# A change to a kernel

A Trainium2 kernel in raw Bass. Each change is traced through the code before it is run; then its result is given, and at the end why.

## The inputs

From the reference program:

~~~python
D_MODEL = 1024
BATCH = 1
SEQ = 512
DEPTH = 1
GRID_W = 64
HEAD_DIM = 64
N_HEADS_DIL = 8
N_HEADS_NA = 8
WIDTH_DIL = N_HEADS_DIL * HEAD_DIM
WIDTH_NA = N_HEADS_NA * HEAD_DIM
DIL_PATTERNS = ((128, 1), (512, 4), (2048, 16))
QUERY_BLOCK = 64
NA_ROWS_MAX = 8
NA_COLS = 16
T5_BUCKETS = 32
T5_MAX_DISTANCE = 1024
D_FF = 2816
CONV_WIDTH = 3
RMS_EPS = 1e-6
IN_SPLITS = (WIDTH_DIL, WIDTH_DIL, WIDTH_DIL, WIDTH_NA, WIDTH_NA, WIDTH_NA, D_MODEL, D_MODEL)
IN_COLS = sum(IN_SPLITS)
DEPTH_2 = 2
CTX_LEN = 256
N_BRANCH = 3
BRANCH_W = 1024
Q_BLOCK = 128
EPS = 1e-6
ROPE_BASE = 10000.0
NEG_INF = -1e30
MLA_HEADS = 8
MLA_NOPE = 64
MLA_ROPE = 32
MLA_V = 128
MLA_Q_RANK = 384
MLA_KV_RANK = 256
DIFF_HEADS = 8
DIFF_HD = 64
DIFF_V = 2 * DIFF_HD
SWA_HEADS = 16
SWA_KV_HEADS = 4
SWA_GROUP = SWA_HEADS // SWA_KV_HEADS
SWA_HD = 64
WINDOW = 128
D_IN = sum(IN_SPLITS_2)
_drawn_inputs = setup_inputs
def setup_inputs(seed=0):
    out = dict(first_inputs(seed))
    for name, value in second_inputs(seed + 1).items():
        if name != "x":
            out[name + "_2"] = value
    return out
def setup_inputs(seed=0):
    import zlib
    import numpy as np
    out = dict(_drawn_inputs(seed))
    spreads = {}
    factors = {'g_mix': 8.0,
     'g_ffn': 3.898,
     'conv_b': 8.0,
     'g_final': 2.714,
     'b_mod_2': 5.188,
     'norm_g_2': 5.635,
     'mla_q_norm_2': 8.0,
     'mla_kv_norm_2': 8.0,
     'diff_lq1_2': 2.911,
     'diff_lk1_2': 8.0,
     'diff_lk2_2': 6.283,
     'diff_subln_2': 8.0,
     'swa_sink_2': 8.0,
     'final_norm_2': 2.865}
    for name, (base, spread) in spreads.items():
        noise = np.random.default_rng([zlib.crc32(name.encode()), seed]).standard_normal(out[name].shape)
        drawn = base * np.exp(spread * noise) if base else spread * noise
        out[name] = __import__('jax').numpy.asarray(drawn.astype(out[name].dtype))
    for name, factor in factors.items():
        out[name] = (out[name] * factor).astype(out[name].dtype)
    return out
~~~

## The kernel

This version passes the check below. Parts that the changes do not touch are left out, as marked.

~~~python
import math
from contextlib import ExitStack
import numpy as np
import concourse.bass as bass
from concourse import mybir
F32 = mybir.dt.float32
F32R = mybir.dt.float32r
ACT = mybir.ActivationFunctionType
ALU = mybir.AluOpType
AXX = mybir.AxisListType.X
D = 1024
NK = D // 128
LAT = 512
CTX = 256
TOK = LAT + CTX
# ... lines 16 to 70 left out
class Stage:
    def __init__(self, kind, **kw):
        self.kind = kind
        self.p = kw
        self.base = {}
    def __getitem__(self, key):
        return self.p.get(key)
    def at(self, base):
        self.base = dict(base)
        return self
def evacs(s):
    return s["chunks"] if s["name"] in TWIN else s["subs"] * s["chunks"] // 2
TWIN = ("dil", "na", "swa",)
BOTH_FIRST = ("dil", "na", "diff", "swa",)
SCALED_LAST = ("swa",)
def plan():
# ... lines 87 to 92 left out
    for l in range(2):
# ... lines 94 to 99 left out
        st += [Stage("merge", name="merge", r=0, subs=1, ctx=cq, l=l)]
        st += [Stage("units", name="diff", n=8, nh=4, nn=0, subs=1, items=2 * ni, chunks=nc, unroll=1, **com)]
        st += [Stage("merge", name="merge", r=1, subs=1, ctx=cq, l=l)]
        st += [Stage("swapre", **com)]
        st += [Stage("units", name="swa", n=8, nh=2, nn=0, subs=1, items=2 * ni, chunks=nc, unroll=1, **com)]
        st += [Stage("merge", name="merge", r=2, subs=1, ctx=cq, l=l)]
        st += [Stage("out", name="layer", ctx=cq, l=l)]
    st += [Stage("norm", what="final", nk=8, size=D, ctx=False), Stage("store")]
    now = {}
# ... lines 109 to 115 stand in the diff
    now["y"] = 1
    for i, s in enumerate(st):
        s.base = dict(now)
# ... lines 119 to 125 stand in the diff
                add(s, ctx_in=32, x_t=4)
            if s["what"] in ("h1", "h2", "layer"):
                add(s, scaled=8, high=8, low_row=8)
        elif k == "mod":
            add(s, mod_copy=4, mod_sum=4)
        elif k == "units":
            n, subs = s["n"], s["subs"]
            add(s, h=n * s["nh"], n=n * s["nn"], scores=n * subs * s["items"], maxed=n * subs * s["items"],
                exped=n * subs * s["items"], normed=n * subs * (1 if s["name"] in SCALED_LAST else s["items"]), rl_mm=n * (s["name"] in SCALED_LAST), transposed=n * subs * s["chunks"] * (2 if s["name"] in TWIN else 1),
# ... lines 135 to 175 left out
def program(nc, w, out, scratch_t5, scratch_na, rows_t5, rows_na):
    stages, totals = plan()
    ctx = ExitStack()
    with ctx:
        def sb(name, shape, dt=F32):
            return ctx.enter_context(nc.sbuf_tensor(name, shape, dt))
# ... lines 182 to 206 left out
        PP = sb("probs", [128, 5120])
# ... lines 208 to 210 left out
        ones = sb("ones", [128, 128])
# ... lines 212 to 219 left out
        AC = sb("norm_scale", [128, 6, NK])
        GS = sb("subln", [128, 2])
        NLAM = sb("neg_lambda", [128, 2])
        LT = sb("lambda_parts", [128, 4])
        SK = sb("sink", [128, 2, 16])
        NSK = sb("neg_sink", [128, 2, 16])
        REL = sb("rel_bias_and_one", [33, 8])
# ... lines 227 to 233 stand in the diff
        MX = sb("row_max", [128, 16])
        PS = ctx.enter_context(nc.psum_tensor("ps", [128, 4096], F32))
        def bank(b, n=512, lo=0):
            return PS[:, 512 * b + lo:512 * b + lo + n]
        SQ = PP[:, 0:2 * TOK].rearrange("p (s t) -> p s t", s=2)
        RS = PP[:, 2 * TOK:3 * TOK]
# ... lines 240 to 242 left out
        EB = PP[:, 4 * TOK + 2 * CTX:4 * TOK + 2 * CTX + 2 * TOK].rearrange("p (s t) -> p s t", s=2)
# ... lines 244 to 256 left out
        def sem(name):
            return ctx.enter_context(nc.semaphore(name))
        S = {k: sem("s_" + k) for k in totals if k not in ("h", "n")}
# ... lines 260 to 294 left out
        def cnt(s, key, t, per, off):
            return t * per + (s.base[key] + off)
# ... lines 297 to 303 left out
        def load_split(sp, s, t, per, off, parts):
# ... lines 305 to 307 left out
            for dst, src in parts:
                sp.dma_start(WRAW[:, k, dst[0], dst[1]], src).then_inc(s_raw[k], 16)
        def cols(wv, c0, n=128, at=0):
            return [((slice(4 * a, 4 * a + 4), slice(at, at + n)), wv[:, 4 * a:4 * a + 4, bass.ds(c0, n)]) for a in (1, 0)]
        def load_plain(sp, s, t, per, off, parts):
# ... lines 313 to 315 left out
            for dst, src in parts:
                sp.dma_start(WN[:, k, dst[0]:dst[0] + dst[1]].rearrange("p (k m) -> p k m", k=dst[2]), src).then_inc(s_plain[k], 16)
# ... lines 318 to 320 left out
        def sp_setup(sp, s):
            def rows(dst0, tile, src):
# ... lines 323 to 366 left out
        def sp_stage(sp, s):
# ... lines 368 to 392 left out
                    def body(t, u, i):
                        load_plain(sp, s, t, 2, u, [((0, 288, 3), wuq[l][:, :, bass.ds(i * 96, 96)]),
                                                    ((288, 384, 2), wukv[l][:, :, bass.ds(i * 192, 192)])])
                        load_split(sp, s, t, 2, u, cols(win2[l], i * 128 + C_Z))
                    repeat(sp, 8, 2, body)
                elif name == "diff":
                    def body(t, u, i):
                        for j, c in enumerate((C_DQ, C_DK, C_DV, C_Z + 1024)):
                            load_split(sp, s, t, 4, j, cols(win2[l], i * 128 + c))
                    repeat(sp, 8, 1, body)
                else:
                    def body(t, u, i):
                        load_split(sp, s, t, 2, 1, cols(win2[l], i * 128 + C_Z + 2048))
                        load_split(sp, s, t, 2, 2, cols(win2[l], i * 128 + (C_SQ + 128)))
# ... lines 407 to 411 left out
                    def body(t, u, i):
                        for j in range(2):
                            if not (isinstance(i, int) and i + j == 0):
                                load_split(sp, s, t, 4, 2 * j, cols(win1, i * 128 + (3072 + 1024 * j)))
                            load_split(sp, s, t, 4, 2 * j + 1, [((slice(2 * a, 2 * a + 2), slice(0, 128)), (wbd, wbn)[j][:, 2 * a:2 * a + 2, bass.ds(i * 128, 128)])
                                                                for a in (1, 0)])
# ... lines 418 to 421 left out
                    def body(t, u, i):
                        load_split(sp, s, t, 4, 2 * u, cols(win2[l], i * 128 + (C_GM + 1024 * s["r"])))
                        load_split(sp, s, t, 4, 2 * u + 1, cols(wb2[l][s["r"]], i * 128))
# ... lines 425 to 435 left out
            elif k == "down":
                for b in range(22):
                    hf, kb = b % 2, b // 2
# ... lines 439 to 449 left out
        def act_high(act, s, t, per, off, nk=NK):
            k = raw_slot(s, t, per, off)
            g = s.base["h"] + off + (t * per if isinstance(t, int) else 2)
            if s["h_end"] is not None and isinstance(t, int) and g >= s["h_end"]:
                return
            act.wait_ge(s_raw[k], half(s, "h", t, per, off) * 32 + 32)
            if g >= 2:
                act.wait_ge(s_h, cnt(s, "h", t, per, off - 1))
            act.activation(WR[:, k, 0:nk], WRAW[:, k, 0:nk], ACT.Copy).then_inc(s_high, 1)
        def dve_low(dve, s, t, per, off, nk=NK):
            k = raw_slot(s, t, per, off)
            g = s.base["h"] + off + (t * per if isinstance(t, int) else 2)
            if s["h_end"] is not None and isinstance(t, int) and g >= s["h_end"]:
                return
            dve.wait_ge(s_high, cnt(s, "h", t, per, off + 1))
            nc.vector.tensor_tensor(WL[:, k, 0:nk], WRAW[:, k, 0:nk], WR[:, k, 0:nk].bitcast(F32), ALU.subtract).then_inc(s_low, 1)
        def mm(*a, **kw):
            return nc.tensor.matmul(*a, **kw)
        def split_steps(pe, s, t, per, off, m, groups, high=HR, low=HL, k0=0, nk=NK, ready=None, since=0):
# ... lines 469 to 522 left out
        def mod_block(pe, s, t, per, off, c, b, at=0):
# ... lines 524 to 526 left out
        def act_mod(act, s, t, per, off, b, at=0):
# ... lines 528 to 544 left out
        def near(j, qt):
            at = 2304 * j + (0, 512, 1152, 1792)[qt]
            return PP[:, at:at + 640]
        def items_of(s, i, sub):
# ... lines 549 to 573 left out
            rows = {"mla": [slice(0, 96)], "diff": [slice(0, 64), slice(64, 128)]}[name]
# ... lines 575 to 633 left out
        def pe_scores(pe, s, t, u, i, sub, side, n_side):
# ... lines 635 to 638 left out
            for group in range(n // size):
# ... lines 640 to 653 left out
                for it, b in here if masks else ():
                    for f, (ml, which) in enumerate(masks):
                        last = mm(PS[:, b + ml:b + ml + 128], IDR[:, :], MASK[which][:, :], start=False, stop=f == len(masks) - 1,
                                  skip_group_check=True)
# ... lines 658 to 661 left out
        def act_exps(act, s, t, u, i, sub, splits, after=lambda idx: None):
            n, per = s["items"], s["unroll"] * s["subs"] * s["items"]
            for idx, it in enumerate(items_of(s, i, sub)):
# ... lines 665 to 670 left out
                src = it["dst"] if s["first"] else PS[:, b + it["lo"]:b + it["hi"]]
# ... lines 672 to 677 left out
        def dve_softmax(dve, s, t, u, i, sub, splits, after=lambda idx: None):
# ... lines 679 to 681 left out
            def maxima(idx):
# ... lines 683 to 685 left out
                src = PS[:, b + it["lo"]:b + it["hi"]]
                if s["first"]:
                    v.tensor_tensor_reduce(out=it["dst"], in0=src, in1=it["bias"], scale=1.0, scalar=-3.0e38, op0=ALU.add, op1=ALU.max,
                                           accum_out=MX[:, idx:idx + 1])
                    v.drain()
                    v.tensor_scalar(NM[:, idx:idx + 1], MX[:, idx:idx + 1], -1.0, None, ALU.mult).then_inc(S["maxed"], 1)
# ... lines 692 to 697 left out
                    v.tensor_reduce(NM[:, idx:idx + 1], src, AXX, ALU.max, negate=True).then_inc(S["maxed"], 1)
# ... lines 699 to 711 left out
                    v.tensor_scalar(it["dst"], it["dst"], RL[:, one], None, ALU.mult).then_inc(S["normed"], 1)
# ... lines 713 to 751 left out
        def spread(s, qts):
            heads, m = (2, 64) if s["name"] in TWIN else (1, 128)
            for qt in qts:
                for j in range(heads):
                    idx = heads * qt + j
                    dst = 4 * 512 + 128 * qt if qt < 4 else 7 * 512 + 256 + 128 * (qt - 4)
                    last = mm(PS[64 * j:64 * j + m, dst:dst + 128], RL[:, idx:idx + 1].to_broadcast([128, m]), ident[:, :], start=True, stop=True,
                              skip_group_check=True)
# ... lines 760 to 836 left out
        def evac_twin(eng, s, t, u, i, j, after=lambda c: None):
            n, per = s["chunks"], s["unroll"]
            chs = chunks_of(s, i, 0)
            for c in range(n):
                eng.wait_ge(S["transposed"], cnt(s, "transposed", t, per * 2 * n, 2 * u * n + 2 * c + j + 1))
                src, dst = turned(s, c, j, 128 * len(chs[c][j][0]))
# ... lines 843 to 847 left out
        def evac_pt(eng, s, t, u, i, sub, which, after=None):
# ... lines 849 to 860 left out
        def evac_cols(s, b, dst, cq, rows=slice(0, 128)):
# ... lines 862 to 898 left out
                    pe_rows_two(pe, s, 3, (tgroups(0, False), tgroups(2, False)), "low_row")
# ... lines 900 to 906 left out
        def side_plan(s):
# ... lines 908 to 911 left out
            at = min([g for g in range(s["items"] // size) if done_by(s, q + k + v, g) >= q] + [s["items"]])
# ... lines 913 to 916 left out
        def pe_rope(pe, s, t, u, name):
            ui = s["unroll"]
            rows = 96 if name == "mla" else 128
# ... lines 920 to 973 left out
        def act_proj_qk(act, s, t, u, i, first=False):
# ... lines 975 to 1004 left out
        def act_qk_high(act, s, t, u, i):
# ... lines 1006 to 1010 left out
            rows = slice(0, 96) if name == "mla" else slice(0, 128)
# ... lines 1012 to 1017 left out
        def dve_qk_low(dve, s, t, u, i):
# ... lines 1019 to 1027 left out
            rows = slice(0, 96) if name == "mla" else slice(0, 128)
# ... lines 1029 to 1041 left out
            v.tensor_tensor(x, x, tmp, ALU.add).then_inc(S["roped"], 1)
            v.drain()
        def dve_proj_qk(dve, s, t, u, i, first=False):
# ... lines 1045 to 1064 left out
        def act_proj_v(act, s, t, u, i, first=False):
# ... lines 1066 to 1075 left out
        def dve_proj_v(dve, s, t, u, i, first=False):
# ... lines 1077 to 1086 left out
            nc.vector.tensor_copy(VB[:, 0:nt, 0:128], PS[:, 0:128 * nt].rearrange("p (a d) -> p a d", d=128)).then_inc(S["v_ev"], 1)
# ... lines 1088 to 1114 left out
        def dve_output(dve, s, t, u, i, sub):
# ... lines 1116 to 1145 left out
            for lo, n, b in groups:
                src = EB[:, 0, lo:lo + n] if name == "diff" else PS[r, 512 * b:512 * b + n]
# ... lines 1148 to 1305 left out
        def load_bias(act, s, i):
            if s["name"] == "dil":
                src = bass.AP(tensor=scratch_t5.tensor, offset=scratch_t5.offset + 2 * i * 131072 + 128,
                              ap=[[1023, 128], [131072, 2], [1, 896]])
                act.dma_start(BT[:, :, :], src).then_inc(S["bias"], 16)
            else:
                for j in range(2):
                    for hf in range(2):
                        off = scratch_na.offset + (2 * i + j) * 64 * 1920 + (1 - hf) * 128 + 63
                        src = bass.AP(tensor=scratch_na.tensor, offset=off, ap=[[1919, 64], [128, 14], [1, 64]])
# ... lines 1316 to 1414 left out
        def dve_units(dve, s):
# ... lines 1416 to 1479 left out
            if name == "na":
# ... lines 1481 to 1483 left out
                nc.vector.drain()
                norm_scale(nc.vector, 1, 32, 0, V_GFFN)
        def norm_source(s, kc):
            what = s["what"]
# ... lines 1488 to 1498 left out
        def pe_rows(pe, s):
            pe.wait_ge(S["ctx_in"], s.base["ctx_in"] + 32)
            for j in range(4):
                for e in range(2):
                    for a in range(2):
# ... lines 1504 to 1511 stand in the diff
            c = w["ctx_2"][0].rearrange("(a p) d -> p a d", p=128)
            for a in range(2):
                act.dma_start(SQ_ROWS[:, a, :], c[:, a, :]).then_inc(S["ctx_in"], 16)
        def tiles_of(ctx):
            return 6 if ctx else 4
        def norm_bank(s):
# ... lines 1518 to 1528 stand in the diff
                last = mm(ps, rows[:, tt:tt + 1].to_broadcast([128, 128]), ident[:, :], start=True, stop=True, skip_group_check=True)
            return last
# ... lines 1531 to 1552 stand in the diff
                    act.wait_ge(S["fin"], s.base["fin"] - 8 + kc + 1)
# ... lines 1554 to 1560 stand in the diff
            if s["what"] == "h1":
                act_high(act, Stage("first", h_end=None).at(s.base), 0, 0, 1)
            if s["what"] in ("h1", "h2", "layer"):
                for kc in range(nk):
                    act.wait_ge(S["scaled"], s.base["scaled"] + kc + 1)
                    for x, lo, n, a, b in norm_source(s, kc):
                        last = act.activation(HR[:, kc, lo:lo + n], TU[:, kc % 2, lo:lo + n], ACT.Identity, bias=b)
                    last.then_inc(S["high"], 1)
# ... lines 1569 to 1582 stand in the diff
            dve.wait_ge(S["spread"], s.base["spread"] + 1)
            def low(kc):
                dve.wait_ge(S["high"], s.base["high"] + kc + 1)
                for x, lo, n, a, b in norm_source(s, kc):
                    last = v.scalar_tensor_tensor(out=HL[:, kc, lo:lo + n], in0=TU[:, kc % 2, lo:lo + n], scalar=b,
                                           in1=HR[:, kc, lo:lo + n].bitcast(F32), op0=ALU.add, op1=ALU.subtract)
                last.then_inc(S["low_row"], 1)
                v.drain()
            for kc in range(s["nk"]):
# ... lines 1592 to 1594 left out
                if s["what"] == "gfinal":
                    last.then_inc(S["fin"], 1)
                if split:
                    last.then_inc(S["scaled"], 1)
# ... lines 1599 to 1609 left out
        def pe_latent(pe, s, g):
            for kc in LROWS[g]:
                pe.wait_ge(S["lat_sq"], s.base["lat_sq"] + kc + 1)
# ... lines 1613 to 1615 left out
            last.then_inc(S["lat_ss"], 1)
        def pe_latent_spread(pe, s, g, base):
            pe.wait_ge(S["lat_ri"], base + g + 1)
            pe_spread(4 + 2 * g, LT2[:, g, :], g == 1 or s["cq"]).then_inc(S["lat_sp"], 1)
        def act_square(act, s, j):
            act.wait_ge(S["mm_ev"], s.base["mm_ev"] + 8 + j + 1)
            n = TOK if j >= 3 or s["cq"] else LAT
            act.activation(LSQ[:, j, 0:n], M[:, j, 0:n], ACT.Square).then_inc(S["lat_sq"], 1)
        def act_latent(act, s, g):
            act.wait_ge(S["lat_ss"], s.base["lat_ss"] + g + 1)
            nt = latent_tiles(s, g)
            sums = bank(5 + 2 * g, 2 * nt, 256).rearrange("p (a e) -> p a e", e=2)
            act.activation(LT2[:, g, 0:nt], sums[:, :, 0], ACT.Sqrt, scale=1.0 / (128 * len(LROWS[g])), bias=EPSB[:, :]).then_inc(S["lat_rs"], 1)
        def dve_latent_inverse(dve, s, g):
            nt = latent_tiles(s, g)
            dve.wait_ge(S["lat_rs"], s.base["lat_rs"] + g + 1)
            nc.vector.reciprocal(LT2[:, g, 0:nt], LT2[:, g, 0:nt]).then_inc(S["lat_ri"], 1)
        def dve_latent(dve, s, g):
            v = nc.vector
            dve.wait_ge(S["lat_sp"], s.base["lat_sp"] + g + 1)
            for kc in LROWS[g]:
                at = (V_QN + 3 * s["l"] + kc) if g == 0 else (V_KVN + 2 * s["l"] + kc - 3)
# ... lines 1638 to 1640 left out
            last.then_inc(S["lat_n"], 1)
            v.drain()
        def pe_stage(pe, s):
            k, l = s.kind, s["l"]
            if k == "setup":
# ... lines 1646 to 1654 left out
                for kc in range(NK):
                    if kc >= 4:
                        pe.wait_ge(S["mm_ev"], kc - 3)
                    for a in range(4):
                        last = nc.tensor.transpose(bank(4 + kc % 4, 128, 128 * a), XROWS[a][:, 128 * kc:128 * kc + 128], ident[:, :])
                    last.then_inc(S["x_t"], 1)
            elif k == "mod":
# ... lines 1662 to 1668 left out
                for g in range(4):
                    pe.wait_ge(s_wmod[g], 16)
                    mod_parts(bank(4 + g), lambda kc: WMOD[:, g, kc, :], 0).then_inc(s_mod, 1)
# ... lines 1672 to 1678 left out
            elif k == "merge":
                subs = s["subs"]
                nk = 4 if subs == 2 else 8
                def body(t, u, i):
                    for j in range(subs):
                        off = u * subs + j
                        gb = j if subs == 2 else 0
                        if s.base["tanh"] + off > 0 or not isinstance(t, int):
                            pe.wait_ge(S["tanh"], cnt(s, "tanh", t, 2, off if subs == 2 else u))
                        pe_split(pe, s, t, 4, 2 * off, 128, tgroups(gb, s["ctx"]))
                        if s.base["merged"] + off > 0:
                            pe.wait_ge(S["merged"], cnt(s, "merged", t, 2, off))
                        pe_split(pe, s, t, 4, 2 * off + 1, 128, tgroups(2 + gb, s["ctx"]), high=YH, low=YL, k0=4 * gb, nk=nk,
                                 ready="y_high" if isinstance(i, int) and i == 0 else None)
                body(0, 0, 0)
                if subs == 1:
                    body(0, 1, 1)
                with pe.Fori(1, 8 // (2 // subs)) as t:
                    for u in range(2 // subs):
                        body(t, u, t * (2 // subs) + u)
# ... lines 1699 to 1723 stand in the diff
                def body(t, u, i):
                    for j in range(2):
                        if not (isinstance(i, int) and i < 2):
                            pe.wait_ge(S["up_ev"], cnt(s, "up_ev", t, 4, 2 * u + j - 3))
                        if isinstance(i, int) and i + j == 0:
                            pe_rows_two(pe, s, 4, (tgroups(0, False), tgroups(1, False)), "low_row")
                        elif not (isinstance(i, int) and i == 0):
                            pe_split(pe, s, t, 4, 2 * u + j, 128, tgroups(2 * u + j, False))
                        if not (isinstance(i, int) and i + j == 0):
                            mod_total(pe, s, t, 4, 2 * u + j - 1, PS[:, bass.ds(i * 4 + (7 * 512 + 2 * j - 2), 2)])
                        mod_block(pe, s, t, 4, 2 * u + j, 1, 6)
# ... lines 1735 to 1740 left out
            elif k == "down":
                for b in range(22):
                    hf, kb = b % 2, b // 2
# ... lines 1744 to 1746 left out
                    for m in range(4):
                        for a in range(2):
                            trio = [(WR[:, k, 4 * a + m], f_high(kb)[:, a]), (WR[:, k, 4 * a + m], f_low(kb)[:, a]), (WL[:, k, 4 * a + m], f_high(kb)[:, a])]
                            for e, (x, y) in enumerate(trio):
                                last = mm(bank(4 * hf + m), x, y, start=kb == 0 and a == 0 and e == 0, stop=kb == 10 and a == 1 and e == 2,
                                          skip_group_check=True)
                    last.then_inc(s_h, 1)
            elif k == "pre":
                pe_rows_two(pe, s, 0, (tgroups(0, s["cq"]), tgroups(2, s["cq"])), "low_row")
                for j in range(2, 6):
                    pe.wait_ge(S["mm_ev"], s.base["mm_ev"] + 8 + j - 1)
# ... lines 1758 to 1763 left out
                pe.wait_ge(S["mm_ev"], s.base["mm_ev"] + 8 + 6)
                mm(bank(2)[0:96, :], TAB["rot_mla"][:, :], Q[0:96, 0:LAT], start=True, stop=True).then_inc(S["rope_mm"], 1)
                pe_latent(pe, s, 1)
            elif k == "swapre":
                for j in range(4):
                    if j >= 2:
                        pe.wait_ge(S["mm_ev"], s.base["mm_ev"] + 8 + j - 1)
                        pe.wait_ge(S["k_out"], s.base["k_out"] + j - 1)
                    pe_split(pe, s, 0, 0, j, 128, tgroups(2 * (j % 2), True))
                for g in range(4):
                    if g == 0:
                        pe.wait_ge(S["mm_ev"], s.base["mm_ev"] + 8 + 4)
                    mm(bank(4 + g), TAB["rot_hd"][:, :], KB[:, g, 0:LAT], start=True, stop=True).then_inc(S["rope_mm"], 1)
                for e in range(2):
# ... lines 1778 to 1780 left out
                    last.then_inc(S["vt_mm"], 1)
            elif k == "store":
                for kc in range(8):
                    a, hf = kc // 2, kc % 2
                    for e in range(4):
                        last = nc.tensor.transpose(bank(kc, 128, 128 * e), XT[:, 4 * hf + e, 128 * a:128 * a + 128], ident[:, :])
                    last.then_inc(S["x_t"], 1)
        YT = (QH, QL, KH, KL)
        SQ_ROWS = PP[:, 4 * TOK:4 * TOK + 2 * D].rearrange("p (a d) -> p a d", a=2)
        def act_stage(act, s):
# ... lines 1791 to 1800 left out
            elif k == "mod":
                for g in range(4):
# ... lines 1803 to 1806 left out
                    act.activation(MPS[:, g % 2, :], bank(4 + g), ACT.Copy).then_inc(S["mod_copy"], 1)
# ... lines 1808 to 1811 left out
            elif k == "merge":
# ... lines 1813 to 1816 left out
                def body(t, u, i):
                    for j in range(subs):
                        off = u * subs + j
                        act_high(act, s, t, 4, 2 * off + 1, 4 if subs == 2 else 8)
                        if isinstance(i, int) and i + j == 0:
                            for kc in range(NK):
                                act.wait_ge(S["y_low"], s.base["y_low"] + kc + 1)
                                act.activation(YH[:, kc, 0:nn], YT[kc % 4][:, 0:nn].bitcast(F32), ACT.Copy).then_inc(S["y_high"], 1)
                        act.wait_ge(s_h, cnt(s, "h", t, 4, 2 * off + 1))
                        if s.base["merged"] + off >= 2 or not isinstance(t, int):
                            act.wait_ge(S["merged"], cnt(s, "merged", t, 2, off - 1))
                        for d, p in evac_cols(s, j if subs == 2 else 0, SQ[:, off % 2, :], s["ctx"]):
                            last = act.activation(d, p, ACT.Tanh, scale=0.5)
                        last.then_inc(S["tanh"], 1)
                        act_high(act, s, t, 4, 2 * off + 2)
                body(0, 0, 0)
                if subs == 1:
                    body(0, 1, 1)
                with act.Fori(1, 8 // (2 // subs)) as t:
                    for u in range(2 // subs):
                        body(t, u, t * (2 // subs) + u)
            elif k == "out":
# ... lines 1839 to 1854 stand in the diff
                with act.Fori(1, 3) as t:
                    for u in range(2):
                        body(t, u, t * 2 + u)
                for u in range(2):
# ... lines 1859 to 1864 stand in the diff
                    act.activation(f_high(kb), F[:, 2 * kb:2 * kb + 2, :], ACT.Copy).then_inc(S["f_high"], 1)
                f_split(0)
                act_high(act, s, 0, 0, 1)
                for kb in range(11):
                    if kb < 10:
                        f_split(kb + 1)
                    for e in range(2):
                        act_high(act, s, 0, 0, 2 * kb + 2 + e)
            elif k == "up":
                def body(t, u, i):
                    act_high(act, s, t, 4, 2 * u + 2)
                    act_mod(act, s, t, 4, 2 * u, 6)
                    act_high(act, s, t, 4, 2 * u + 3)
                    act_mod(act, s, t, 4, 2 * u + 1, 6)
                    act.wait_ge(S["up_ev"], cnt(s, "up_ev", t, 4, 2 * u + 2))
                    G = PP[:, 1024 * u + 512:1024 * u + 1024]
                    act.activation(G, G, ACT.Gelu_apprx_tanh).then_inc(S["gelu"], 1)
# ... lines 1882 to 1892 left out
            elif k == "swapre":
                for j in range(4):
                    act_high(act, s, 0, 0, j + 1)
                    if j < 2:
# ... lines 1897 to 1900 left out
                        last.then_inc(S["k_out"], 1)
# ... lines 1902 to 1906 left out
        def dve_stage(dve, s):
            k, l = s.kind, s["l"]
            v = nc.vector
            if k == "setup":
# ... lines 1911 to 1920 left out
                v.drain()
                v.tensor_scalar(CS[:, :, :, :], CS[:, :, :, :], 0.5, None, ALU.mult)
                v.drain().then_inc(s_cs, 1)
# ... lines 1924 to 1932 left out
                v.drain()
# ... lines 1934 to 1936 left out
                v.drain().then_inc(s_lam, 1)
# ... lines 1938 to 1942 left out
                for ll in range(2):
                    li = 0.8 - 0.6 * math.exp(-0.3 * ll)
                    v.tensor_tensor(NLAM[:, ll:ll + 1], LT[:, 2 * ll + 1:2 * ll + 2], LT[:, 2 * ll:2 * ll + 1], ALU.subtract)
                    v.drain()
                    v.tensor_scalar(NLAM[:, ll:ll + 1], NLAM[:, ll:ll + 1], -li, None, ALU.add)
                for kc in range(NK):
                    dve.wait_ge(S["x_t"], kc + 1)
                    v.tensor_copy(XT[:, kc, :], bank(4 + kc % 4)).then_inc(S["mm_ev"], 1)
                v.drain().then_inc(S["y"], 1)
            elif k == "mod":
                dve.wait_ge(S["mod_sum"], s.base["mod_sum"] + 4)
                modulation(v, 0, 16, PS[:, 0:32], V_BADA)
                v.drain()
# ... lines 1956 to 1960 left out
            elif k == "merge":
                subs = s["subs"]
                nn = TOK if s["ctx"] else LAT
                def y_split(kc):
# ... lines 1965 to 1967 left out
                    v.drain()
                    v.tensor_tensor(YL[:, kc, 0:nn], Y[:, kc, 0:nn], YT[kc % 4][:, 0:nn].bitcast(F32), ALU.subtract).then_inc(S["y_low"], 1)
                def body(t, u, i):
                    for j in range(subs):
                        off = u * subs + j
                        first = isinstance(i, int) and i + j == 0
                        for kc in range(3 if first else 0):
                            y_split(kc)
                        dve_low(dve, s, t, 4, 2 * off + 1, 4 if subs == 2 else 8)
                        for kc in range(3 if first else NK, NK):
                            y_split(kc)
                        dve_low(dve, s, t, 4, 2 * off + 2)
                        dve.wait_ge(S["tanh"], cnt(s, "tanh", t, 2, off + 1))
                        dve.wait_ge(s_h, cnt(s, "h", t, 4, 2 * off + 2))
                        fresh = j == 0 if subs == 2 else s["r"] == 0
                        groups = evac_cols(s, 2 + j if subs == 2 else 2, SQ[:, off % 2, :], s["ctx"])
                        for d, p in groups:
                            v.scalar_tensor_tensor(out=d, in0=d, scalar=1.0, in1=p, op0=ALU.add, op1=ALU.mult)
                        v.drain()
                        dst = M[:, i, 0:nn] if isinstance(i, int) else M[:, bass.ds(i, 1), 0:nn].rearrange("p a t -> p (a t)")
                        if fresh:
                            v.tensor_scalar(dst, SQ[:, off % 2, 0:nn], 0.5, None, ALU.mult).then_inc(S["merged"], 1)
                        else:
                            v.scalar_tensor_tensor(out=dst, in0=SQ[:, off % 2, 0:nn], scalar=0.5, in1=dst, op0=ALU.mult, op1=ALU.add)\
                             .then_inc(S["merged"], 1)
                        v.drain()
# ... lines 1994 to 1999 left out
            elif k == "out":
# ... lines 2001 to 2005 left out
                if s["ctx"]:
                    dve_rows(dve, s)
                    v.drain()
                def body(t, u, i):
                    dve_low(dve, s, t, 2, u + 1)
                    dve.wait_ge(s_h, cnt(s, "h", t, 2, u + 1))
                    for lo, n, ps in tgroups(2 * u, s["ctx"]):
                        c = 0 if lo == 0 else 1
                        big = XT if lo == 0 else CT
                        dst = big[:, bass.ds(i, 1), :].rearrange("p a t -> p (a t)")
# ... lines 2016 to 2026 stand in the diff
                    b = 1024 * (u % 2)
                    v.tensor_tensor(F[:, bass.ds(i, 1), :].rearrange("p a t -> p (a t)"), PP[:, b:b + 512], PP[:, b + 512:b + 1024], ALU.mult)
                    v.drain()
                def body(t, u, i):
                    for j in range(2):
                        dve_low(dve, s, t, 4, 2 * u + j + 2)
                        dve.wait_ge(s_h, cnt(s, "h", t, 4, 2 * u + j + 1))
                        b = 1024 * u + 512 * j
                        U, ps = PP[:, b:b + 512], bank(2 * u + j)
                        c = i + NF * j
                        cw = [VT[:, bass.ds(c + b, 1)] for b in (V_CW0, V_CW1, V_CW2, V_CB)]
                        v.tensor_scalar(U, ps, cw[1], cw[3], ALU.mult, ALU.add)
                        v.drain()
                        v.scalar_tensor_tensor(out=U[:, 1:512], in0=ps[:, 0:511], scalar=cw[0], in1=U[:, 1:512], op0=ALU.mult, op1=ALU.add)
                        v.drain()
                        v.scalar_tensor_tensor(out=U[:, 0:511], in0=ps[:, 1:512], scalar=cw[2], in1=U[:, 0:511], op0=ALU.mult, op1=ALU.add)\
                         .then_inc(S["up_ev"], 1)
                        if j == 0 and not (isinstance(i, int) and i == 0):
                            gated(t, u - 1, i - 1)
# ... lines 2046 to 2055 left out
                v.drain()
                for a, (m0, c, g) in enumerate(((56, 0, V_NG), (56, 1, V_NG), (80, 0, V_NG + 8), (80, 1, V_NG + 8))):
                    norm_scale(v, a + 2, m0, c, g)
            elif k == "down":
# ... lines 2060 to 2066 left out
                for kb in range(11):
                    if kb < 10:
                        f_split(kb + 1)
                    for e in range(2):
                        dve_low(dve, s, 0, 0, 2 * kb + 2 + e)
                for hf in range(2):
                    dve.wait_ge(s_h, s.base["h"] + 21 + hf)
                    for m in range(4):
# ... lines 2075 to 2080 stand in the diff
                        dve_low(dve, s, 0, 0, j + 1)
                    dve.wait_ge(s_h, s.base["h"] + j + 1)
                    rows = slice(0, 96) if j == 5 else slice(0, 128)
                    dst = Q if j == 5 else M[:, j, :]
                    for d, p in evac_cols(s, 2 * (j % 2), dst, s["cq"] or j >= 3, rows):
                        last = v.tensor_copy(d, p)
                    last.then_inc(S["mm_ev"], 1)
# ... lines 2088 to 2091 left out
                v.drain()
                dve_rope(dve, s, 0, 0, 1, Q[0:96, 0:LAT], 96, 2, TAB["cos_mla"][:, :], TAB["sin_mla"][:, :])
                v.tensor_copy(KH[64:96, :], Q[64:96, :])
                v.drain()
# ... lines 2096 to 2098 left out
            elif k == "swapre":
                for j in range(4):
# ... lines 2101 to 2103 left out
                    if j < 2:
                        for e in range(2):
                            last = v.tensor_copy(KB[64 * e:64 * e + 64, 2 * j + 1, :], PS[64:128, b:b + TOK])
                        last.then_inc(S["mm_ev"], 1)
                    else:
                        v.tensor_copy(PP[:, TOK * (j - 2):TOK * (j - 1)], PS[:, b:b + TOK]).then_inc(S["mm_ev"], 1)
                dve.wait_ge(S["k_out"], s.base["k_out"] + 2)
                v.drain()
                for g in range(4):
                    dve_rope(dve, s, g, 0, 1, KB[:, g, 0:LAT], 128, 4 + g, TAB["cos_hd"][:, :], TAB["sin_hd"][:, :])
                for e in range(2):
                    dve.wait_ge(S["vt_mm"], s.base["vt_mm"] + e + 1)
                    v.tensor_copy(VB[:, :, 128 * e:128 * e + 128], PS[:, 1024 * e:1024 * e + TOK].rearrange("p (a d) -> p a d", d=128))
            elif k == "store":
                for kc in range(8):
                    a, hf = kc // 2, kc % 2
                    dve.wait_ge(S["x_t"], s.base["x_t"] + 8 + kc + 1)
                    v.tensor_copy(YM[:, 1024 * a + 512 * hf:1024 * a + 512 * hf + 512], bank(kc)).then_inc(s_out, 1)
# ... lines 2122 to 2128 left out
        def fence(eng, me, s):
            eng.drain().then_inc(s_fence[me], 1)
# ... lines 2131 to 2171 left out
def kernel(**inputs):
# ... lines 2173 to 2185 left out
    scratch_t5 = nc.dram_tensor("scratch_t5", (8, 128, 1024), _mybir.dt.float32).ap()
    scratch_na = nc.dram_tensor("scratch_na", (8, 64, 1920), _mybir.dt.float32).ap()
# ... lines 2188 to 2192 left out
~~~

## The check

Each version is built for the chip and then run in the instruction-level simulator with its race detector on. The run must end, and the outputs must be finite and agree with the reference within bounds. A version can fail by a data race, a semaphore race, a deadlock, NaN or inf, wrong values, a read of memory that it has not written, or a refusal by the build. The simulator fills memory that was never written with NaN and refuses most reads of bytes that still belong to an earlier tile.

## Change 1, to the kernel above

~~~diff
--- before.py
+++ after.py
@@ -109,7 +109,7 @@
     def add(s, **kw):
         for k, v in kw.items():
             now[k] = now.get(k, 0) + v
-    keys = ("h n square square_mm rstd scaled high low_row lat_sq lat_ss lat_rs lat_ri lat_sp lat_n rinv spread fin down_ev x_t mm_ev rope_in rope_mm roped q_mm k_mm k_out q_out kv_ev kv_low vt_in vt_mm v_ev z_ev tanh scores maxed exped normed "
+    keys = ("h n square added square_mm rstd scaled high low_row lat_sq lat_ss lat_rs lat_ri lat_sp lat_n rinv spread fin down_ev x_t mm_ev rope_in rope_mm roped q_mm k_mm k_out q_out kv_ev kv_low vt_in vt_mm v_ev z_ev tanh scores maxed exped normed "
             "pt_act pt_dve rl_mm transposed o_done o_sq o_ss o_rs y bias merged up_ev gelu f_high f_low y_low y_high m_high m_low out_ev ctx_in mod_copy mod_sum qk_high qk_low").split()
     for k in keys:
         now[k] = 0
@@ -119,7 +119,7 @@
         s.index = i
         k = s.kind
         if k == "norm":
-            add(s, square=s["nk"], square_mm=s["nk"], rstd=1, rinv=1, spread=1)
+            add(s, square=s["nk"], added=s["nk"] - 1, square_mm=1, rstd=1, rinv=1, spread=1)
             if s["what"] == "gfinal":
                 add(s, fin=8)
             if s["rows"]:
@@ -227,7 +227,7 @@
         EPSB = sb("eps", [128, 1])
         NM = sb("neg_max", [128, 16])
         SL = sb("exp_sum", [128, 16])
-        RT = sb("rstd_rows", [128, 6])
+        RT = sb("rstd_rows", [128, 8])
         LT2 = sb("latent_rstd_rows", [128, 2, 6])
         SE = sb("sink_exp", [128, 16])
         RL = sb("exp_sum_inv", [128, 16])
@@ -1504,8 +1504,8 @@
                         kc = 2 * j + e
                         last = nc.tensor.transpose(bank(4 + j, 128, 256 * e + 128 * a), SQ_ROWS[:, a, 128 * kc:128 * kc + 128], ident[:, :])
                 last.then_inc(S["x_t"], 1)
-        def dve_rows(dve, s):
-            for j in range(4):
+        def dve_rows(dve, s, part=range(4)):
+            for j in part:
                 dve.wait_ge(S["x_t"], s.base["x_t"] + 8 + j + 1)
                 nc.vector.tensor_copy(CT[:, 2 * j:2 * j + 2, :], bank(4 + j).rearrange("p (e t) -> p e t", e=2))
         def act_rows(act):
@@ -1518,11 +1518,15 @@
             return 6 if s["what"] in ("h2", "final") or s["l"] == 1 else 0
         def done_in_out(s):
             return norm_bank(s) == 6
-        def pe_sums(b, kc, ctx):
-            for tt in range(tiles_of(ctx)):
-                last = mm(bank(b, 2, 2 * tt), SQ[:, kc % 2, 128 * tt:128 * tt + 128], ones[:, 0:2], start=kc + tt == 0, stop=kc == NK - 1,
-                          skip_group_check=True)
-            last.then_inc(S["square_mm"], 1)
+        def squares(kc, lo, n):
+            return RS[:, lo:lo + n] if kc == 0 else SQ[:, kc % 2, lo:lo + n]
+        def dve_add(dve, s, kc, ctx):
+            dve.wait_ge(S["square"], s.base["square"] + kc + 1)
+            n = TOK if ctx else LAT
+            nc.vector.tensor_tensor(RS[:, 0:n], RS[:, 0:n], squares(kc, 0, n), ALU.add).then_inc(S["added"], 1)
+            nc.vector.drain()
+        def warm_root(act):
+            act.activation(RT[:, 6:7], EPSB[:, :], ACT.Sqrt)
         def pe_spread(dst, rows, ctx):
             for tt in range(tiles_of(ctx)):
                 ps = bank(dst, 128, 128 * tt) if tt < 4 else bank(dst + 1, 128, 128 * (tt - 4))
@@ -1531,22 +1535,25 @@
         def pe_norm(pe, s):
             if s["rows"]:
                 pe_rows(pe, s)
-            for kc in range(6 if done_in_out(s) else 0, NK):
-                pe.wait_ge(S["square"], s.base["square"] + kc + 1)
-                pe_sums(norm_bank(s), kc, s["ctx"])
+            pe.wait_ge(S["added"], s.base["added"] + NK - 1)
+            for tt in range(tiles_of(s["ctx"])):
+                last = mm(bank(norm_bank(s), 2, 2 * tt), RS[:, 128 * tt:128 * tt + 128], ones[:, 0:2], start=True, stop=True, skip_group_check=True)
+            last.then_inc(S["square_mm"], 1)
             pe.wait_ge(S["rinv"], s.base["rinv"] + 1)
             pe_spread(4, RT, s["ctx"]).then_inc(S["spread"], 1)
         def act_row(act, s, kc):
             for x, lo, n, a, b in norm_source(s, kc):
-                last = act.activation(SQ[:, kc % 2, lo:lo + n], x, ACT.Square)
+                last = act.activation(squares(kc, lo, n), x, ACT.Square)
             last.then_inc(S["square"], 1)
         def act_norm(act, s):
             nk = s["nk"]
+            if s["what"] == "h1":
+                warm_root(act)
             if s["what"] in ("h1", "h2", "layer"):
                 act_high(act, Stage("first", h_end=None).at(s.base), 0, 0, 0)
             for kc in range(7 if done_in_out(s) else 0, nk):
-                if s.base["square_mm"] + kc > 1:
-                    act.wait_ge(S["square_mm"], s.base["square_mm"] + kc - 1)
+                if kc >= 3:
+                    act.wait_ge(S["added"], s.base["added"] + kc - 2)
                 if s["what"] == "gfinal":
                     act.wait_ge(S["down_ev"], s.base["down_ev"] - 8 + kc + 1)
                 if s["what"] == "layer" and s["l"] == 0:
@@ -1554,7 +1561,7 @@
                 act_row(act, s, kc)
                 if kc == (7 if done_in_out(s) else 3) and s["what"] in ("h2", "layer"):
                     act_high(act, Stage("first", h_end=None).at(s.base), 0, 0, 1)
-            act.wait_ge(S["square_mm"], s.base["square_mm"] + nk)
+            act.wait_ge(S["square_mm"], s.base["square_mm"] + 1)
             nt = tiles_of(s["ctx"])
             sums = bank(norm_bank(s), 2 * nt).rearrange("p (a e) -> p a e", e=2)
             act.activation(RT[:, 0:nt], sums[:, :, 0], ACT.Sqrt, scale=1.0 / s["size"], bias=EPSB[:, :]).then_inc(S["rstd"], 1)
@@ -1569,14 +1576,21 @@
         def dve_norm(dve, s):
             v = nc.vector
             split = s["what"] in ("h1", "h2", "layer")
+            if s["what"] == "layer" and s["l"] == 0:
+                for j in range(2):
+                    dve_low(dve, Stage("first", h_end=None).at(s.base), 0, 0, j)
+            for kc in range(6 if done_in_out(s) else 4 if s["rows"] else 1, NK):
+                dve_add(dve, s, kc, s["ctx"])
             if s["rows"]:
-                dve_rows(dve, s)
-            if s["what"] in ("h2", "layer"):
+                dve_rows(dve, s, (0, 1))
+            if s["what"] == "h2" or s["l"] == 1:
                 for j in range(2):
                     dve_low(dve, Stage("first", h_end=None).at(s.base), 0, 0, j)
             dve.wait_ge(S["rstd"], s.base["rstd"] + 1)
             nt = tiles_of(s["ctx"])
             v.reciprocal(RT[:, 0:nt], RT[:, 0:nt]).then_inc(S["rinv"], 1)
+            if s["rows"]:
+                dve_rows(dve, s, (2, 3))
             if s["what"] == "h1":
                 for j in range(2):
                     dve_low(dve, Stage("first", h_end=None).at(s.base), 0, 0, j)
@@ -1699,25 +1713,13 @@
             elif k == "out":
                 if s["ctx"]:
                     pe_rows(pe, s)
-                def out_sums(u, t):
-                    for tt in range(tiles_of(s["ctx"])):
-                        last = mm(bank(6, 2, 2 * tt), SQ[:, u, 128 * tt:128 * tt + 128], ones[:, 0:2], start=False, stop=False,
-                                  skip_group_check=True)
-                    last.then_inc(S["square_mm"], 1)
                 def body(t, u, i):
                     if s.base["out_ev"] + u - 1 > 0 or not isinstance(t, int):
                         pe.wait_ge(S["out_ev"], cnt(s, "out_ev", t, 2, u - 1))
                     pe_split(pe, s, t, 2, u, 128, tgroups(2 * u, s["ctx"]), ready="m_low" if isinstance(i, int) and i == 0 else None)
-                    if not isinstance(t, int):
-                        pe.wait_ge(S["square"], cnt(s, "square", t, 2, u - 1))
-                        out_sums(u, t)
                 for u in range(2):
                     body(0, u, u)
-                for u in range(2):
-                    body(1, u, 2 + u)
-                    pe.wait_ge(S["square"], s.base["square"] + u + 1)
-                    pe_sums(6, u, s["ctx"])
-                with pe.Fori(2, 4) as t:
+                with pe.Fori(1, 4) as t:
                     for u in range(2):
                         body(t, u, t * 2 + u)
             elif k == "up":
@@ -1839,16 +1841,18 @@
                 nn = TOK if s["ctx"] else LAT
                 for kc in range(NK):
                     act.activation(HR[:, kc, 0:nn], M[:, kc, 0:nn], ACT.Copy).then_inc(S["m_high"], 1)
+                warm_root(act)
                 def body(t, u, i):
                     act_high(act, s, t, 2, u + 1)
                     if isinstance(i, int) and i == 0:
                         return
                     act.wait_ge(S["out_ev"], cnt(s, "out_ev", t, 2, u))
-                    if not isinstance(t, int) or 2 * t + u > 2:
-                        act.wait_ge(S["square_mm"], cnt(s, "square_mm", t, 2, u - 2))
+                    if not isinstance(t, int) or t == 3:
+                        act.wait_ge(S["added"], cnt(s, "added", t, 2, u - 3))
                     for big, lo, n in [(XT, 0, LAT)] + ([(CT, LAT, CTX)] if s["ctx"] else []):
                         src = big[:, i - 1, :] if isinstance(i, int) else big[:, bass.ds(i - 1, 1), :].rearrange("p a t -> p (a t)")
-                        last = act.activation(SQ[:, 1 - u, lo:lo + n], src, ACT.Square)
+                        dst = squares(0, lo, n) if isinstance(i, int) and i == 1 else SQ[:, 1 - u, lo:lo + n]
+                        last = act.activation(dst, src, ACT.Square)
                     last.then_inc(S["square"], 1)
                 for u in range(2):
                     body(0, u, u)
@@ -1859,6 +1863,7 @@
                     body(3, u, 6 + u)
             elif k == "down":
                 act_rows(act)
+                warm_root(act)
                 def f_split(kb):
                     if kb >= 6:
                         act.wait_ge(s_h, s.base["h"] + 2 * (kb - 6) + 2)
@@ -2016,11 +2021,10 @@
                         gate = MOD[:, bass.ds(i + g0, 1), c]
                         last = v.scalar_tensor_tensor(out=dst, in0=ps, scalar=gate, in1=dst, op0=ALU.mult, op1=ALU.add)
                     last.then_inc(S["out_ev"], 1)
-                with dve.Fori(0, 3) as t:
-                    for u in range(2):
-                        body(t, u, t * 2 + u)
-                for u in range(2):
-                    body(3, u, 6 + u)
+                    if i >= 3:
+                        dve_add(dve, s, i - 2, s["ctx"])
+                for i in range(8):
+                    body(i // 2, i % 2, i)
             elif k == "up":
                 def gated(t, u, i):
                     dve.wait_ge(S["gelu"], cnt(s, "gelu", t, 2, u + 1))
@@ -2075,6 +2079,10 @@
                         kc = 4 * hf + m
                         v.scalar_tensor_tensor(out=XT[:, kc, :], in0=bank(kc), scalar=MOD[:, 40 + kc, 0:1], in1=XT[:, kc, :],
                                                op0=ALU.mult, op1=ALU.add).then_inc(S["down_ev"], 1)
+                    if hf == 0:
+                        v.drain()
+                        for kc in range(1, 4):
+                            dve_add(dve, s, kc, False)
             elif k == "pre":
                 for j in range(6):
                     if j:
~~~

### Trace

1. The hunks in order.
   - `keys`, `plan()`: a new semaphore `added`, NK-1 = 7 per norm; `square_mm` drops from 8 to 1 per norm.
   - `RT` grows from 6 to 8 columns (8 bytes per partition).
   - `dve_rows` takes a `part`.
   - `pe_sums` is replaced by `squares`, `dve_add` and `warm_root`: RS is the accumulator, SQ the two slots.
   - `pe_norm`: one set of matmuls over RS into `norm_bank(s)`, after 7 adds.
   - `act_row`, `act_norm`: kc = 0 goes to RS; from kc = 3 there is a wait on `added`; one wait on `square_mm`.
   - `dve_norm`: a new early `dve_low` for "layer" with l == 0, the add loop, and split `dve_rows`.
   - `out` on PE: `out_sums` and its square waits go.
   - `out` on ACT: the slot wait moves to `added`, and the first square goes to RS.
   - `down` on ACT: `warm_root`. `out` on DVE: unrolled loop with adds. `down` on DVE: adds 1 to 3 after the first half.

2. New operands. `warm_root` reads `EPSB` and writes `RT[:, 6:7]`, legal for ScalarE and inside 8 columns. `dve_add` reads two fp32 SBUF operands on the same partitions. `ones[:, 0:2]` was already a moving operand. In `pe_norm` each tile writes its own two columns with `start=True`. By the Trainium skill's PSUM page the first matmul of a group clears the written bits of the whole bank but not the data, so the earlier tiles' finished sums stay. This closes.

3. Norm "h1". ACT: kc = 0 writes RS, kc = 1 SQ[1], kc = 2 SQ[0], with no wait on adds. kc = 3 waits `added >= base+1`, and add 1 is the one that read SQ[1]. kc = 7 waits base+5, and add 5 read SQ[1]. DVE runs adds 1..7, add kc waiting `square >= base+kc+1`. For "h1" both `dve_low` calls come after the reciprocal, as before. Add 1 needs two squares, both free of adds. No cycle; PE then sees `added = base+7`.

4. Stage `out` feeding a norm with `done_in_out`. DVE runs i = 0..7, and for i >= 3 does `dve_add(i-2)`: adds 1..5. `dve_norm` begins at 6, so 5+2 = 7, matching the plan. ACT body at i writes the square of kc = i-1. At i = 1 the target is RS; i = 2 (u = 0) writes SQ[1], i = 3 (u = 1) SQ[0]. At i = 4 (t = 2, u = 0) the wait is `2*2 + base + 0 - 3` = base+1 if that trip is inside the Fori with per = 2, the right add for SQ[1]. At t = 3, u = 1 it is base+4: kc = 6 overwrites SQ[0], last read by add 4. Add 1 on DVE comes at i = 3, after `out_ev` of i = 3, and needs square base+2, which ACT gives at i = 2. No circular wait here. The Fori bounds on the ACT side are left out.

5. `down` and "gfinal". Down does adds 1..3 against its own base, which equals gfinal's because down adds neither `square` nor `added`. `dve_norm` with `rows` starts at 4, giving 3+4 = 7. Which stage carries `rows` is left out, but this sum, and the `fin`-only wait of the "layer" l = 0 squares, fit gfinal. Could DVE block in down? Add 1 needs two gfinal squares; ACT takes them after `down_ev` base+1 and base+2, already given by the four evacuations of hf = 0. Square 3 waits `added` base+1, given by add 1. The chain moves, provided that no fence holds ACT back; that code is left out, though ACT's own `down_ev` waits suggest none.

6. The row split. Spread writes bank 4 (and bank 5 with ctx) after `rinv`. `dve_rows(dve, s, (0, 1))`, which reads banks 4 and 5, stands before the reciprocal that increments `rinv`, on the same engine. Parts 2 and 3 read banks 6 and 7 and stand before the loop that increments `fin`. Orderly.

7. Norm "layer" with l == 0. `norm_bank` returns 0, since the name is neither "h2" nor "final" and l is not 1, so `done_in_out` is false. ACT therefore starts at kc = 0. Its order is:
   - `act_high(..., 0, 0, 0)`, giving `s_high` = base h + 1;
   - squares 0, 1 and 2, each after a `fin` wait;
   - at kc = 3, `if kc >= 3: act.wait_ge(S["added"], s.base["added"] + kc - 2)`, that is `added >= base+1`;
   - square 3;
   - only then, by `if kc == (7 if done_in_out(s) else 3) and s["what"] in ("h2", "layer")`, `act_high(..., 0, 0, 1)`, which brings `s_high` to base h + 2.

8. DVE for the same stage. The first lines of `dve_norm` are now `if s["what"] == "layer" and s["l"] == 0: for j in range(2): dve_low(..., 0, 0, j)`. `dve_low` runs `dve.wait_ge(s_high, cnt(s, "h", t, per, off + 1))`: base h + 1 for j = 0, base h + 2 for j = 1. `dve_add(1)`, the first increment of `added` in this stage, comes after both. Does ACT need that add before its second `act_high`? By step 7 it does. DVE waits for `s_high = base h + 2`; ACT can give that only after `added = base + 1`; DVE gives that only after the wait.

9. Is there a way out?
   - `h_end=None` in the `Stage("first")` means neither helper returns early.
   - `added` cannot be ahead: gfinal ends at exactly 7 by step 5, which is this stage's base.
   - `s_high` is one increment per weight. Down's calls at offsets 22 and 23 could run ahead, but down consumes 22 weights and this norm issues the next two itself, so an early issue there would count them twice; the `h_end` test exists to stop that.
   - PE increments neither semaphore, so its progress changes nothing.

10. The same pattern elsewhere. In "h2", and in "layer" with l == 1, ACT starts at kc = 7 and issues the second `act_high` after square 7, which waits `added` base+5. Adds 1..5 are done in `out`, and the `dve_low` calls follow adds 6 and 7, which need all eight squares, given before that `act_high`. No cycle there.

11. Weighing. Buffers, counts and banks hold together in the printed lines. The hoisted `dve_low` for the first layer of the second model closes a cycle between VectorE and ScalarE on `s_high` and `added`, independent of timing. Earlier stages show no certain fault, so the forecast is that the run stops in that norm, with ACT at square 3 and DVE at its second weight split.

Verdict before the run: it deadlocks (chance of passing: 4 in 100).

### Result

The version deadlocked.

~~~text
DeadlockException: Deadlock detected!
simulate(): machine quiescent with 42 timeline(s) still parked — deadlock:
  core 0 I-15307: parked on SemWait { wait: SyncWait { sync_type: semaphore, id: 101, ant_name: Some("s_added"), wait_mode: sem_ge_imm, wait_value: Some(22), wait_reg: None }, receive_overhead_ns: 4 }
  core 0 I-19354: parked on SemWait { wait: SyncWait { sync_type: semaphore, id: 166, ant_name: Some("s_whigh"), wait_mode: sem_ge_imm, wait_value: Some(132), wait_reg: None }, receive_overhead_ns: 7 }
  core 0 I-23163: parked on SemWait { wait: SyncWait { sync_type: semaphore, id: 96, ant_name: Some("barrier_Pool_Activation_PE_DVE_SP_gather"), wait_mode: sem_ge_imm, wait_value: Some(4), wait_reg: None }, receive_overhead_ns: 8 }
  core 0 I-4596: parked on SemWait { wait: SyncWait { sync_type: semaphore, id: 101, ant_name: Some("s_added"), wait_mode: sem_ge_imm, wait_value: Some(28), wait_reg: None }, receive_overhead_ns: 29 }
[cut]
~~~

## Trying a fix

Steps 7 and 8 found this cycle. With three norms finished, the `added` base is 21: `s_added` 22 is ScalarE's wait before square 3 and 28 is TensorE's wait for seven adds. `s_whigh` 132 matches VectorE's hoisted wait for the second weight.

~~~diff
--- before.py
+++ after.py
@@ -1560,5 +1560,5 @@
                     act.wait_ge(S["fin"], s.base["fin"] - 8 + kc + 1)
                 act_row(act, s, kc)
-                if kc == (7 if done_in_out(s) else 3) and s["what"] in ("h2", "layer"):
+                if kc == (7 if done_in_out(s) else 2) and s["what"] in ("h2", "layer"):
                     act_high(act, Stage("first", h_end=None).at(s.base), 0, 0, 1)
             act.wait_ge(S["square_mm"], s.base["square_mm"] + 1)
~~~

ScalarE now issues the second `act_high` after square 2, before any wait on `added`. Both hoisted `dve_low` calls can finish, and add 1 then releases square 3. Only the "layer" norm with l == 0 moves, and no count or buffer changes. The left-out load code could tie the second weight to something later, though that is unlikely, and the hidden second-model stages have not yet run with RS as accumulator. Chance of passing: 87 in 100.

The patched version passed the check.

The passing run bears out the cycle on `added` and the weight splits; the patched version was not run on a chip. The patch cures the fault and keeps the hoist. It gives up one order: in this norm a late second weight now holds back square 3 as well. The reading of `s_whigh` 132 rests on left-out lines, the semaphore's declaration and the weight base. The forecast's worry about the left-out load code did not come true.

## Why change 1 failed

The rule comes from the code: each engine runs its stream in order, and two waits on two engines, each with its increment behind the other, never end.

In the kernel before the change, ScalarE's slot wait was on `square_mm`, incremented by TensorE's sums, which in this norm did not depend on `dve_low`; so VectorE could wait there safely.

A chip would hang too: the Trainium skill's page on hangs names unsatisfiable semaphore waits as a cause.

The trace in hindsight. Steps 7 and 8 decided it. One statement is false: step 4 ends by saying that the Fori bounds on the ACT side are left out, but `with act.Fori(1, 3) as t:` is printed in the kernel. So t = 2 is inside that loop, and the condition that step 4 left open holds; the verdict does not rest on it. Step 9 rested partly on left-out lines (the plan's count of weights for down, the `h_end` setting); step 5 on the unseen fences and on which stage carries `rows`. The result settles that `s_added` did not run ahead, and that the run got past h1, h2 and gfinal, as step 11 expected. Step 10's finding that "h2" and "layer" with l == 1 have no cycle is supported by the patched version, which leaves that order in place and passed.

To carry over. When a buffer-reuse wait is moved from one engine's semaphore to another's, list everything the new signalling engine waits for before the increment that the wait needs, and check that none of it depends, directly or through another engine, on what the waiting engine does after the new wait. Make the same check when a wait is moved ahead of such an increment.
